# A change to a kernel

A Trainium2 kernel in raw Bass. Each change is traced through the code before it is run; then its result is given, and at the end why.

## The inputs

From the reference program:

~~~python
D_MODEL = 1024
BATCH = 1
SEQ = 512
DEPTH = 2
DEC_BATCH = 8
DEC_SEQ = 4
PAST_LEN = 2048
PAGE_SIZE = 128
HEAD_DIM = 64
NSA_W = D_MODEL // 2
GM_W = D_MODEL // 4
POOL_W = D_MODEL // 4
MIX_W = NSA_W + GM_W + POOL_W
N_HEADS = NSA_W // HEAD_DIM
N_KV_HEADS = 2
GROUP = N_HEADS // N_KV_HEADS
CMP_STRIDE = 16
CMP_LEN = 2 * CMP_STRIDE
CMP_HID = HEAD_DIM
SLC_BLOCK = 64
SLC_TOPK = 16
WINDOW = 512
WIN_QB = 128
SLC_QC = 32
FORCE_SCORE = 1.0e4
ROPE_THETA = 10000.0
SCALE = HEAD_DIM ** -0.5
GM_HEADS = GM_W // HEAD_DIM
GM_CHUNK = 128
POOL_GROUPS = 4
POOL_GW = POOL_W // POOL_GROUPS
POOL_WINDOWS = (2, 4, 8, 16)
POOL_HIST = max(POOL_WINDOWS) - 1
D_FF = 256 * ((8 * D_MODEL // 3 + 255) // 256)
ALPHA = (2 * DEPTH) ** 0.25
BETA = (8 * DEPTH) ** -0.25
LN_EPS = 1e-5
Q_W = N_HEADS * HEAD_DIM
KV_W = 2 * N_KV_HEADS * HEAD_DIM
GATE_W = 3 * N_HEADS
N_IN = SPLITS[-1] + POOL_W
kernel_name = 'nsa_gmlp_pool_hybrid_step'
~~~

The reference program's inputs, by name, type and shape:

~~~text
x_prompt: float32 [1, 512, 1024]
x_sample: float32 [8, 4, 1024]
cache_kv_cmp: float32 [2, 160, 128, 2, 2, 64]
cache_kv_slc: float32 [2, 160, 128, 2, 2, 64]
state_kv_win: float32 [2, 8, 512, 2, 2, 64]
state_pool: float32 [2, 8, 15, 256]
page_table: int32 [8, 16]
ln_g: float32 [2, 3, 1024]
ln_b: float32 [2, 3, 1024]
ffn_w_in: float32 [2, 2, 1024, 5632]
ffn_w_out: float32 [2, 2, 2816, 1024]
w_in: float32 [2, 1024, 2072]
w_o: float32 [2, 1024, 1024]
cmp_pe: float32 [2, 2, 32, 64]
cmp_w1: float32 [2, 2, 32, 64, 64]
cmp_w2: float32 [2, 2, 64, 64]
gm_ln_g: float32 [2, 256]
gm_ln_b: float32 [2, 256]
gm_ws: float32 [2, 4, 128, 128]
gm_b: float32 [2, 4, 128]
pool_w: float32 [2, 4, 64, 64]
pool_scale: float32 [2, 256]
~~~

## The kernel

This version passes the check below. Parts that the changes do not touch are left out, as marked.

~~~python
import numpy as np
import concourse.bass as bass
from concourse import mybir
from contextlib import ExitStack
F32 = mybir.dt.float32
FR = mybir.dt.float32r
BF16 = mybir.dt.bfloat16
I32 = mybir.dt.int32
ACT = mybir.ActivationFunctionType
ALU = mybir.AluOpType
X = mybir.AxisListType.X
ds = bass.ds
P = 128
DEPTH, D, DFF = 2, 1024, 2816
TP, B, TS = 512, 8, 4
NS = B * TS
T = TP + NS
TH = T // 2
KD, KF = D // P, DFF // P
PAST, PAGE, NPG = 2048, 128, 16
HD, SCALE = 64, 64 ** -0.5
ALPHA = (2 * DEPTH) ** 0.25
EPS, NEG = 1e-5, -1e30
CW, NCH = 352, 6
PJW = CW * NCH
C_KV, C_GT, C_U, C_V, C_P = 512, 1280, 1304, 1560, 1816
NT = TP // P
ROWS = [P] * NT + [NS]
AT = dict(keys_1=0, cmp_scores=1, cmp_turn=3, cmp_turn_back=5, cmp_output=7, turn_selection=11,
          expand=13, keys_2=15, keys_3=17, win_scores=18, win_maxima=20, win_spread=22, win_values=25,
          mask_0=20, mask_1=22, slc_new=27, slc_maxima=29, slc_spread=31, slc_values=42, slc_values_1=47,
          slc_values_2=52, slc_values_3=57, slc_turn=59, turn_outputs=62)
CP_STEPS = [(0, 1), (1, 1), (0, 0), (2, 1), (1, 0), (3, 1), (2, 0), (3, 0)]
NPHYS = B * NPG * 5 // 4
LOT = 8
NW = 4
NC_S, NC_P = PAST // 16 - 1, TP // 16 - 1
NTOP = 13
WINS = (2, 4, 8, 16)
NWI, NWO, NCR = 50, 22, 18
# ... lines 41 to 56 left out
def at(l, per_layer, n):
    return l * per_layer + n
def build(nc, x_in, wi, wo, cmp_t, slc_k, slc_v, win_k, win_v, win_rows, hist_rows, table, par, consts, tri,
          o_x, o_cmp_p, o_cmp_s, o_slc_p, o_slc_s, o_win_p, o_win_s, o_pool_p, o_pool_s, o_gv):
    ctx = ExitStack()
    sb = lambda n, s, d=F32: ctx.enter_context(nc.sbuf_tensor(n, s, d))
    sem = lambda n: ctx.enter_context(nc.semaphore(n))
    with ctx:
# ... lines 65 to 72 left out
        WI = sb("WI", [P, 2, 16, P])
        at_wo = -(-nc.sbuf_base // 32) * 32
        WO = sb("WO", [P, 2, KF * P])
# ... lines 76 to 85 left out
        wi_hi = over("wi_hi", [P, 2, 16, P], FR, offset=at_m)
# ... lines 87 to 91 left out
        wi_lo = over("wi_lo", [P, 2, 16, P], FR, offset=at_wi)
        wo_lo = over("wo_lo", [P, 2, KF * P], FR, offset=at_wo)
        xs_flat = over("xs", [P, 2 * KD * T + P - NS], FR, offset=at_m + 4 * XS)
        xs = xs_flat[:, 0:2 * KD * T].rearrange("p (a k t) -> p a k t", a=2, k=KD)
# ... lines 96 to 104 left out
        PS = ctx.enter_context(nc.psum_tensor("PS", [P, 8, 512], F32))
# ... lines 106 to 116 left out
        WOF = WO[:, :, :].rearrange("p a n -> p (a n)")
# ... lines 118 to 125 left out
        W0 = WI[:, 0, :, :].rearrange("p k n -> p (k n)")
# ... lines 127 to 151 left out
        w1 = WI[:, 0, :, :]
        expand = WI[0:32, 1, :, :]
        w2 = prm("w2", HD).rearrange("p (c d) -> p c d", c=2)
        x_loaded, par_loaded, tab_loaded = sem("x_loaded"), sem("par_loaded"), sem("tab_loaded")
        con_loaded = sem("con_loaded")
        wi_full = [sem("wi_full0"), sem("wi_full1")]
        wo_full = [sem("wo_full0"), sem("wo_full1")]
        cr_full = [sem("cr_full0"), sem("cr_full1")]
        wi_done, wo_done, cr_freed = sem("wi_done"), sem("wo_done"), sem("cr_freed")
        sil_ready, gu_freed = sem("sil_ready"), sem("gu_freed")
        y_ready, y_added, sq_ready = sem("y_ready"), sem("y_added"), sem("sq_ready")
        sums_ready, stats_ready, var_ready, std_ready = (sem("sums_ready"), sem("stats_ready"), sem("var_ready"),
                                                         sem("std_ready"))
        xn_ready, x_ready = sem("xn_ready"), sem("x_ready")
# ... lines 166 to 183 left out
        wi_rounded, wi_split = sem("wi_rounded"), sem("wi_split")
        wo_rounded, wo_split = sem("wo_rounded"), sem("wo_split")
        h_rounded, h_split = sem("h_rounded"), sem("h_split")
        x_split, first_split = sem("x_split"), sem("first_split")
        waited = sem("waited")
        def own(eng):
            eng.sem_inc(waited, 1)
# ... lines 191 to 193 left out
        def _(sp):
            def load_wi(l, s, p):
                sp.wait_ge(wi_done, at(l, NWI, s + 1))
                sp.dma_start(WI[:, p, :, :], wi[ds(l * NWI + s, 1), :, :].rearrange("o p (k n) -> p (o k) n", k=16)
                             ).then_inc(wi_full[p], 16)
            def load_wo(l, s, p):
                sp.wait_ge(wo_done, at(l, NWO, s + 1))
                sp.dma_start(WO[:, p, :], wo[ds(l * NWO + s, 1), :, :].rearrange("o p n -> p (o n)")
                             ).then_inc(wo_full[p], 16)
            def ffn_in(l, bi):
                with sp.Fori(0, KF // 2) as i:
                    for p in range(2):
                        load_wi(l, bi + 2 * i + p, p)
            def ffn_out(l, bo):
                with sp.Fori(0, KD // 2) as i:
                    for p in range(2):
                        load_wo(l, bo + 2 * i + p, p)
            def load_pages(l, first, n, src, p, width):
                with sp.Fori(0, n // LOT) as g:
                    pages = nc.values_load_multi_w_load_instructions(
                        pt_sb[0:1, ds(first + LOT * g, LOT)], engines=[mybir.EngineType.SP],
                        min_val=0, max_val=NPHYS - 1)[1]
                    for j, page in enumerate(pages):
                        sp.dma_start(CR[:, p, ds((LOT * g + j) * width, width)],
                                     src[ds(l * NPHYS + page, 1), :, :].rearrange("o p n -> p (o n)")
                                     ).then_inc(cr_full[p], 16)
            sp.dma_start(pt_sb[:, :], table).then_inc(tab_loaded, 16)
            sp.dma_start(C[:, :], consts).then_inc(con_loaded, 16)
            sp.dma_start(TRI[:, :, :], tri).then_inc(con_loaded, 16)
            sp.dma_start(x[:, :, :], x_in).then_inc(x_loaded, 16)
            sp.wait_ge(tab_loaded, 16)
            own(sp)
            with sp.Fori(0, DEPTH) as l:
                ffn_in(l, 0)
                load_wi(l, KF, 0)
                load_wi(l, KF + 1, 1)
                sp.wait_ge(wi_done, at(l, NWI, KF + 2))
                own(sp)
                with sp.Fori(0, B // 2) as i:
                    for p in range(2):
                        b = 2 * i + p
                        load_wo(l, b, p)
                        sp.wait_ge(cr_freed, at(l, NCR, b + 1))
                        own(sp)
                        load_pages(l, b * NPG, NPG, cmp_t, p, 256)
                with sp.Fori(0, NCH // 2) as i:
                    for p in range(2):
                        load_wo(l, KD + 2 * i + p, p)
                sp.wait_ge(wo_done, at(l, NWO, KD + NCH + 2))
                own(sp)
                def load_pairs(first, src):
                    with sp.Fori(0, B // 4) as i:
                        for p in range(2):
                            sp.wait_ge(cr_freed, at(l, NCR, first + 1 + 2 * i + p))
                            own(sp)
                            load_pages(l, (2 * i + p) * 2 * NPG, 2 * NPG, src, p, 128)
                load_pairs(B, slc_k)
                for p, src in ((0, win_k), (1, win_v)):
                    sp.wait_ge(cr_freed, at(l, NCR, B + 4 + p + 1))
                    sp.dma_start(CR[:, p, :], src[ds(l, 1), :, :].rearrange("o p n -> p (o n)")
                                 ).then_inc(cr_full[p], 16)
                load_pairs(B + 6, slc_v)
                with sp.Fori(0, 2) as i:
                    for p in range(2):
                        load_wi(l, KF + 2 + 2 * i + p, p)
                ffn_in(l, KF + 6)
                ffn_out(l, KD + NCH)
            sp.wait_ge(x_ready, 24 * DEPTH + 8 + 1)
            sp.dma_start(o_x, x[:, :, :]).then_inc(out_stored, 16)
            sp.wait_ge(out_stored, 16)
        @block.gpsimd
        def _(pool):
            nc.gpsimd.memset(Qblk[:, :, :, :, :], 0.0)
            nc.gpsimd.memset(gmv[:, :, :], 1.0)
            nc.gpsimd.memset(pad, 0.0)
            pool.drain()
            nc.gpsimd.tensor_tensor(xs_flat[:, 2 * KD * T:2 * KD * T + P - NS], pad, pad, ALU.subtract)
            pool.drain().then_inc(set_up, 1)
            def low_wo(n, p):
                pool.wait_ge(wo_rounded, n)
                nc.gpsimd.tensor_tensor(wo_lo[:, p, :], WO[:, p, :], wo_hi[p][:, :].bitcast(F32),
                                        ALU.subtract).then_inc(wo_split, 1)
            def low_x(n):
                for k in range(KD):
                    pool.wait_ge(x_ready, n + k)
                    nc.gpsimd.tensor_tensor(xs[:, 1, k, :], x[:, k, :], xs[:, 0, k, :].bitcast(F32),
                                            ALU.subtract).then_inc(x_split, 1)
            low_x(2)
            with pool.Fori(0, DEPTH) as l:
                pool.wait_ge(x_ready, at(l, 24, 8 + 1))
                own(pool)
                pool.dma_start(PR[:, :], par[ds(l, 1), :, :].rearrange("o p n -> p (o n)")).then_inc(par_loaded, 16)
                low_wo(at(l, NCH + KD, 1), 0)
                low_x(at(l, 24, 8 + 2))
                low_wo(at(l, NCH + KD, 2), 1)
                with pool.Fori(0, NCH // 2 - 1) as i:
# ... lines 290 to 292 left out
                own(pool)
# ... lines 294 to 302 left out
                own(pool)
# ... lines 304 to 306 left out
                                   pj[:, 0:NT, c0:c0 + 256]).then_inc(stored, 16)
                    if os is not None:
                        pool.dma_start(lw(os, "o s n -> (o s) n"), pj[0:NS, NT, c0:c0 + 256]).then_inc(stored, 16)
                    else:
                        pool.dma_start(ows[:, 508:512, :], pj[0:NS, NT, c0:c0 + 256]).then_inc(stored, 16)
                pool.wait_ge(gv_ready, at(l, 1, 1))
                own(pool)
                pool.dma_start(lw(o_gv, "o s n -> (o s) n"), pj[0:NS, NT, C_V:C_V + 256]).then_inc(stored, 16)
                pool.wait_ge(wi_rounded, at(l, 2 * KF, KF + 1))
                nc.gpsimd.tensor_tensor(wi_lo[:, 0, :, :], WI[:, 0, :, :], wi_hi[:, 0, :, :].bitcast(F32),
                                        ALU.subtract).then_inc(first_split, 1)
                low_x(at(l, 24, 16 + 2))
                with pool.Fori(0, KD // 2) as i:
                    for p in range(2):
                        low_wo(at(l, NCH + KD, NCH + p + 1) + 2 * i, p)
                low_x(at(l, 24, 24 + 2))
            pool.wait_ge(stored, 16 * 11 * DEPTH)
        @block.tensor
        def _(pe):
            def mm(out, lhsT, rhs, start, stop):
                return nc.tensor.matmul(out, lhsT, rhs, start=start, stop=stop, skip_group_check=True)
            def three(out, ws, xk, first, last):
                for n, (i, j) in enumerate(((0, 0), (0, 1), (1, 0))):
                    r = mm(out, ws[i], xk[j], first and n == 0, last and n == 2)
                return r
            def ffn_in(l, f, bi, x_at):
                def item(n, p, first=False):
                    if first:
                        pe.wait_ge(first_split, at(l, 2, f + 1))
                    else:
                        pe.wait_ge(wi_split, at(l, 2 * (KF - 1), (KF - 1) * f) + n)
                    pe.wait_ge(gu_freed, at(l, 44, 22 * f + 1) + n)
                    own(pe)
                    for k in range(KD):
                        if first:
                            pe.wait_ge(x_split, at(l, 24, x_at + k + 1))
                        for side in range(2):
                            for a in range(2):
                                last = three(PS[:, 4 * p + 2 * side + a, 0:TH],
                                             [w[:, p, 8 * side + k, :] for w in (wi_hi, wi_lo)],
                                             [xs[:, part, k, a * TH:(a + 1) * TH] for part in range(2)],
                                             k == 0, k == KD - 1)
                    last.then_inc(wi_done, 1)
                item(0, 0, True)
                item(1, 1)
                with pe.Fori(0, (KF - 2) // 4) as i:
                    for q in range(4):
                        item(4 * i + q + 2, q % 2)
            def ffn_out_3(l, bo, y0):
                def item(i, p, first=False):
                    pe.wait_ge(wo_split, at(l, NCH + KD, NCH + p + 1) + 2 * i)
                    pe.wait_ge(y_added, at(l, 24, y0 + p + 1) + 2 * i)
                    own(pe)
                    for k in range(KF):
                        n = (k >= KH[0]) + (k >= KH[1])
                        hi = h_hi[n][:, k - (0, KH[0], KH[1])[n], :]
                        if first and k % 2 == 0:
                            pe.wait_ge(h_split, at(l, KF // 2, k // 2 + 1))
                        for a in range(2):
                            last = three(PS[:, 2 * p + a, 0:TH],
                                         [w[:, k * P:(k + 1) * P] for w in (wo_hi[p], wo_lo[:, p, :])],
                                         [hi[:, a * TH:(a + 1) * TH], h_lo[:, k, a * TH:(a + 1) * TH]],
                                         k == 0, k == KF - 1)
                    last.then_inc(wo_done, 1)
                item(0, 0, True)
                item(0, 1)
                with pe.Fori(1, KD // 2) as i:
                    for p in range(2):
                        item(i, p)
            def ffn_out(l, f, bo, y0, beside=None):
                pe.wait_ge(gu_freed, at(l, 44, 22 * (f + 1) + 2))
                own(pe)
                with pe.Fori(0, KD // 2) as i:
                    for p in range(2):
                        pe.wait_ge(wo_full[p], 16 * (at(l, NWO // 2, bo // 2 + 1) + i))
                        pe.wait_ge(y_added, at(l, 24, y0 + p + 1) + 2 * i)
                        if beside:
                            beside(i, p, 0)
                        for k in range(KF):
                            for a in range(2):
                                last = mm(PS[:, 2 * p + a, 0:TH], WO[:, p, k * P:(k + 1) * P],
                                          h[:, k, a * TH:(a + 1) * TH], k == 0, k == KF - 1)
                        last.then_inc(wo_done, 1)
                        if beside:
                            beside(i, p, 1)
            def ln_stats(l, s):
                pe.wait_ge(sums_ready, at(l, 3, s + 1))
                for i, src in enumerate((ysum, qsum)):
                    for a in range(2):
                        last = mm(PS[:, 4 + 2 * i + a, 0:TH], ones, src[:, a * TH:(a + 1) * TH], True, True)
                last.then_inc(stats_ready, 1)
            def project(l):
                def product(p, t, k):
# ... lines 400 to 403 left out
                def chunk(i, p):
# ... lines 405 to 410 left out
                    pe.drain().then_inc(wo_done, 1)
                pe.wait_ge(wo_split, at(l, NCH + KD, 1))
                pe.wait_ge(pj_freed, at(l, 30, 5))
                own(pe)
                for k in range(KD):
                    pe.wait_ge(x_split, at(l, 24, 8 + (k + 2 if k < KD - 1 else KD)))
# ... lines 417 to 420 left out
                pe.drain().then_inc(wo_done, 1)
                chunk(0, 1)
                with pe.Fori(1, NCH // 2) as i:
                    for p in range(2):
                        chunk(i, p)
            def rows_to_cols(l):
                pe.wait_ge(pj_freed, at(l, 30, 30 + 5))
                pe.wait_ge(rope_ready, at(l, 5, 5))
                own(pe)
                for u in range(10):
                    pe.wait_ge(tr_freed, at(l, 10, u + 1))
                    if u >= 8:
                        own(pe)
# ... lines 434 to 452 left out
            def hidden(v, prompt=False):
                for j in range(8):
                    for kv in range(2 if prompt else 1):
# ... lines 456 to 462 left out
                        last = mm(out, w1[:, 8 * (v % 2) + j, :], src, j == 0 and kv == 0, j == 7)
                last.then_inc(cm_ready, 1)
            def compressed(base, v, n):
# ... lines 466 to 468 left out
                own(pe)
                if c == 0:
                    last = mm(PS[0:HD, 6, 0:2 * n], w2[:, 0, :], hb[:, :, 0:n], True, True)
                else:
                    for kv in range(2):
                        last = mm(PS[0:n, 7, kv * HD:(kv + 1) * HD], hb[:, kv, 0:n], w2[:, 1, :], True, True)
                last.then_inc(w2_ready, 1)
            def compress_pe(l):
                pe.wait_ge(wi_full[0], 16 * at(l, NWI // 2, KF // 2 + 1))
# ... lines 478 to 480 left out
                for c in range(2):
                    for a in range(2):
                        for j in range(8):
                            last = mm(PS[0:HD, 7, c:c + 1], w1[:, 8 * c + j, a * HD:(a + 1) * HD],
# ... lines 485 to 487 left out
            def compress_beside(l):
                def beside(i, p, after):
                    base = at(l, 18, 0) + 4 * i
                    if not after:
                        pe.wait_ge(cr_full[p], 16 * (at(l, CR_DMAS, NPG) + NPG * i))
                    for v in (2 * p, 2 * p + 1):
                        if after:
                            compressed(base, v, NC_S)
                        else:
                            pe.wait_ge(cm_freed, base + v + 1)
                            hidden(v)
                    if not after:
                        pe.drain().then_inc(cr_freed, 1)
                return beside
# ... lines 502 to 509 left out
            def cmp_scores(l):
                pe.wait_ge(sk_freed, at(l, 8, 4 + 2))
                own(pe)
                for b in range(B):
                    last = mm(PS[0:NC_S, 6, b * 32:(b + 1) * 32], kcT[:, b, :], Qblk[:, b, :, :, :], b == 0, True)
# ... lines 515 to 527 left out
            def cmp_output(l):
                pe.wait_ge(sm_dve, at(l, 18, 3))
                mm(PS[0:64, 7, 0:32], S[0:NC_S, 768:832], cst("selmap", NC_S), True, True)
                for b in range(B):
                    last = mm(PS[:, 5, b * 32:(b + 1) * 32], vc[0:NC_S, b, :], S[0:NC_S, 512 + b * 32:544 + b * 32],
                              b == 0, True)
                last.then_inc(sm_pe, 1)
            def turn_selection(l):
                pe.wait_ge(sm_dve, at(l, 18, 4))
                own(pe)
                nc.tensor.transpose(PS[0:32, 7, 0:64], S[0:64, 832:864], ident[0:64, 0:64]).then_inc(sm_pe, 1)
            def expand_selection(l):
                pe.wait_ge(sm_dve, at(l, 18, 5))
                pe.wait_ge(wi_full[1], 16 * at(l, NWI // 2, KF // 2 + 1))
                for c in range(NPG):
                    last = mm(PS[:, 6 + c // 8, c % 8 * 64:c % 8 * 64 + 64], expand[:, c, :], S[0:32, 864:928],
                              c % 8 == 0, True)
                last.then_inc(sm_pe, 1)
            def win_scores(l):
                pe.wait_ge(sk_freed, at(l, 8, 8 + 2))
                own(pe)
                pe.wait_ge(cr_full[0], 16 * at(l, CR_DMAS, 8 * NPG + 1))
                for b in range(B):
                    for c in range(NW):
                        mm(PS[:, 6 + b // 4, (b % 4 * NW + c) * 32:(b % 4 * NW + c + 1) * 32],
                           CR[:, 0, b * 512 + c * P:b * 512 + (c + 1) * P], Qblk[:, b, :, :, :],
                           b % 4 == 0 and c == 0, True)
                mm(PS[0:NS, 5, 0:256], knew[:, 1, :], Qblk[:, :, :, :, :], True, True).then_inc(sm_pe, 1)
# ... lines 556 to 561 left out
            def spread_maxima(l, d):
                pe.wait_ge(sm_dve, at(l, 18, d))
                mm(PS[:, 7, 0:256], ones, diag, True, True).then_inc(sm_pe, 1)
            def denominators(l, d, sums):
                pe.wait_ge(sm_dve, at(l, 18, d))
                for n, part in enumerate(sums):
                    last = mm(PS[:, 6, 0:256], ones, part, n == 0, n == len(sums) - 1)
                last.then_inc(sm_pe, 1)
            def win_values(l):
                c0 = C_KV + 512 + P
                mm(PS[:, 5, 0:256], pj[0:NS, NT, c0:c0 + P], snew, True, False)
                pe.wait_ge(cr_full[1], 16 * at(l, CR_DMAS, 8 * NPG + 1))
                pw = Rw.rearrange("p (c r) -> p c r", c=NW)
                for b in range(B):
                    for c in range(NW):
                        last = mm(PS[:, 5, b * 32:(b + 1) * 32], CR[:, 1, (b * NW + c) * P:(b * NW + c + 1) * P],
# ... lines 578 to 595 left out
            def slc_new_scores(l):
                pe.wait_ge(sm_dve, at(l, 18, 11))
                mm(PS[0:NS, 5, 0:256], knew[:, 0, :], Qblk[:, :, :, :, :], True, True).then_inc(sm_pe, 1)
            def slc_values(l, j):
# ... lines 600 to 617 left out
            def slc_turn(l):
# ... lines 619 to 624 left out
            def turn_outputs(l):
# ... lines 626 to 661 left out
            def prompt_attention(l, pieces):
                def unit(u):
                    return u // 16, u // 4 % 4, u // 2 % 2, u % 2
                def scores(u):
# ... lines 666 to 671 left out
                    mm(PS[:, u % 2, n - P:n], TRI[:, 1, :], TRI[:, 0, :], False, True).then_inc(sc_ready, 1)
# ... lines 673 to 759 left out
            def mixer_out(l):
# ... lines 761 to 763 left out
                with pe.Fori(0, 2) as i:
                    for p in range(2):
                        pe.wait_ge(wi_full[p], 16 * (at(l, NWI // 2, (KF + 2) // 2 + 1) + i))
                        for q in range(2):
                            pe.wait_ge(y_added, at(l, 24, 8 + 2 * p + q + 1) + 4 * i)
# ... lines 769 to 776 left out
            pe.sem_inc(wo_done, 2)
            pe.sem_inc(cr_freed, 2)
            pe.wait_ge(con_loaded, 32)
            pe.wait_ge(x_loaded, 16)
            pe.wait_ge(set_up, 1)
            own(pe)
            with pe.Fori(0, DEPTH) as l:
# ... lines 784 to 791 left out
                prompt_attention(l, {
# ... lines 793 to 795 left out
                    AT["expand"]: lambda: expand_selection(l),
                    AT["keys_2"]: lambda: slc_scores(l, 2), AT["keys_3"]: lambda: slc_scores(l, 3),
                    AT["win_scores"]: lambda: win_scores(l), AT["win_maxima"]: lambda: turn_maxima(l, 7),
                    AT["win_spread"]: lambda: spread_maxima(l, 8),
                    AT["win_values"]: lambda: (denominators(l, 9, [colx]), win_values(l)),
                    AT["slc_new"]: lambda: slc_new_scores(l), AT["slc_maxima"]: lambda: turn_maxima(l, 12),
                    AT["slc_spread"]: lambda: spread_maxima(l, 13),
                    AT["slc_values"]: lambda: (denominators(l, 14, quarter_sums), slc_values(l, 0)),
                    AT["slc_values_1"]: lambda: slc_values(l, 1), AT["slc_values_2"]: lambda: slc_values(l, 2),
                    AT["slc_values_3"]: lambda: slc_values(l, 3), AT["slc_turn"]: lambda: slc_turn(l),
                    AT["turn_outputs"]: lambda: turn_outputs(l)})
# ... lines 807 to 812 left out
                ffn_in(l, 1, KF + 6, 16)
# ... lines 814 to 816 left out
        def _(act):
            def af(out, in_, func, **kw):
                return nc.scalar.activation(out, in_, func, **kw)
            def round_wi(l, bi, p, i):
                act.wait_ge(wi_full[p], 16 * (at(l, NWI // 2, bi // 2 + 1) + i))
                af(wi_hi[:, p, :, :], WI[:, p, :, :], ACT.Copy).then_inc(wi_rounded, 1)
            def round_wo(l, bo, p, i):
                act.wait_ge(wo_full[p], 16 * (at(l, NWO // 2, bo // 2 + 1) + i))
                af(wo_hi[p][:, :], WO[:, p, :], ACT.Copy).then_inc(wo_rounded, 1)
            def ffn_in(l, f, bi):
                def silu(i, p):
                    act.wait_ge(wi_done, at(l, NWI, (KF + 6) * f + p + 3) + 2 * i)
                    act.wait_ge(gu_freed, at(l, 44, 22 * f + p + 1) + 2 * i)
                    af(sil[:, p, :, :], PS[:, 4 * p:4 * p + 2, 0:TH], ACT.Silu).then_inc(sil_ready, 1)
                with act.Fori(0, KF // 2 - 1) as i:
                    for p in range(2):
                        silu(i, p)
                        round_wi(l, bi, p, i + 1)
                silu(KF // 2 - 1, 0)
                if f == 1:
                    round_wo(l, KD + NCH, 0, 0)
                silu(KF // 2 - 1, 1)
            def round_h(l):
                with act.Fori(0, KH[0] // 2) as i:
# ... lines 841 to 849 left out
            def squares_3(l):
                def square(i, p):
                    act.wait_ge(y_added, at(l, 24, 16 + p + 3) + 2 * i)
                    af(sq, x[:, ds(2 * i + p, 1), :].rearrange("p o t -> p (o t)"), ACT.Square).then_inc(sq_ready, 1)
                with act.Fori(0, KD // 2 - 1) as i:
# ... lines 855 to 859 left out
            def squares(l, s, beside=None):
                with act.Fori(0, KD // 2) as i:
                    for p in range(2):
                        if beside:
                            beside(i, p)
                        act.wait_ge(y_added, at(l, 24, 8 * s + p + 3) + 2 * i)
                        af(sq, x[:, ds(2 * i + p, 1), :].rearrange("p o t -> p (o t)"), ACT.Square)\
                            .then_inc(sq_ready, 1)
            def ln(l, s):
# ... lines 869 to 871 left out
                for k in range(KD):
                    act.wait_ge(xn_ready, at(l, 24, 8 * s + k + 1))
                    af(xs[:, 0, k, :], x[:, k, :], ACT.Identity, bias=lnp[:, s, 1, k:k + 1],
                       scale=lnp[:, s, 0, k:k + 1])
                    act.drain()
                    af(x[:, k, :], x[:, k, :], ACT.Identity, bias=lnp[:, s, 1, k:k + 1],
                       scale=lnp[:, s, 0, k:k + 1]).then_inc(x_ready, 1)
            def project(l):
# ... lines 880 to 885 left out
                with act.Fori(0, NCH // 2 - 1) as i:
# ... lines 887 to 906 left out
            def compress_beside(l):
                def beside(i, p):
                    for v in (2 * p, 2 * p + 1):
                        gelu(at(l, 18, 0) + 4 * i, v, NC_S)
                return beside
# ... lines 912 to 937 left out
            def prompt_attention(l):
# ... lines 939 to 946 left out
                for u in range(64 + 3):
# ... lines 948 to 956 left out
                    for j, name in ((1, "keys_1"), (2, "keys_2"), (3, "keys_3")):
# ... lines 958 to 961 left out
                    if u == AT["win_spread"] + 1:
                        cols_exp(l, Rw, 3)
                    if u - AT["slc_spread"] - 2 in range(4):
                        slc_exp(l, u - AT["slc_spread"] - 2)
            def pooling(l):
                for g in range(4):
                    act.wait_ge(pl_ready, at(l, 4, g + 1))
                    for a in range(2):
                        last = af(cat[g % 2 * HD:g % 2 * HD + HD, 6 + g // 2, a * TH:(a + 1) * TH],
                                  PS[0:HD, (7, 4)[a], 0:TH], ACT.Copy, scale=prm("ps", HD)[:, g:g + 1])
                    last.then_inc(pl_done, 1)
            act.sem_inc(hid_ready, 1)
            act.sem_inc(x_ready, 1)
            act.sem_inc(sk_freed, 2)
            act.wait_ge(x_loaded, 16)
            for k in range(KD):
                af(xs[:, 0, k, :], x[:, k, :], ACT.Copy).then_inc(x_ready, 1)
            with act.Fori(0, DEPTH) as l:
                round_wi(l, 0, 0, 0)
                round_wi(l, 0, 1, 0)
                ffn_in(l, 0, 0)
                compress_pe(l)
                squares(l, 0, compress_beside(l))
                round_wo(l, KD, 0, 0)
                ln(l, 0)
                round_wo(l, KD, 1, 0)
                project(l)
# ... lines 989 to 995 left out
                pooling(l)
                squares(l, 1)
                round_wi(l, KF + 6, 0, 0)
                ln(l, 1)
                round_wi(l, KF + 6, 1, 0)
                ffn_in(l, 1, KF + 6)
                round_h(l)
                squares_3(l)
                ln(l, 2)
        @block.vector
        def _(dve):
            V = nc.vector
            def settle():
                dve.drain()
            def tt(out, a, b, op):
                return V.tensor_tensor(out, a, b, op)
            def ffn_in(l, f):
                def low_wi(n, p, done):
                    dve.wait_ge(wi_rounded, at(l, 2 * KF, KF * f + 1) + n)
                    tt(wi_lo[:, p, :, :], WI[:, p, :, :], wi_hi[:, p, :, :].bitcast(F32), ALU.subtract)\
                        .then_inc(done, 1)
                def product(i, p):
                    dve.wait_ge(sil_ready, at(l, 44, 22 * f + p + 1) + 2 * i)
                    V.scalar_tensor_tensor(h[:, ds(2 * i + p, 1), :].rearrange("p o (a t) -> p (o a) t", a=2),
                                           sil[:, p, :, :], 0.5, PS[:, 4 * p + 2:4 * p + 4, 0:TH],
                                           ALU.mult, ALU.mult).then_inc(gu_freed, 1)
                if f == 0:
                    low_wi(0, 0, first_split)
                low_wi(1, 1, wi_split)
                with dve.Fori(0, KF // 2 - 1) as i:
                    for p in range(2):
                        product(i, p)
                        low_wi(2 * i + p + 2, p, wi_split)
                for p in range(2):
                    product(KF // 2 - 1, p)
            def low_h(l):
                with dve.Fori(0, KH[0] // 2) as i:
                    dve.wait_ge(h_rounded, at(l, KF // 2, 1) + i)
                    tt(h_lo[:, ds(2 * i, 2), :], h[:, ds(2 * i, 2), :], h_hi[0][:, ds(2 * i, 2), :].bitcast(F32),
                       ALU.subtract).then_inc(h_split, 1)
                for n, k in ((1, KH[0]), (1, KH[0] + 2), (2, KH[1])):
                    dve.wait_ge(h_rounded, at(l, KF // 2, k // 2 + 1))
                    o = k - KH[n - 1]
                    tt(h_lo[:, k:k + 2, :], h[:, k:k + 2, :], h_hi[n][:, o:o + 2, :].bitcast(F32), ALU.subtract)\
                        .then_inc(h_split, 1)
            def add_y(l, s, beside=None):
# ... lines 1042 to 1044 left out
                with dve.Fori(0, KD // 2) as i:
                    for p in range(2):
                        if beside:
                            beside(i, p, 0)
                        if s == 1:
                            dve.wait_ge(y_ready, at(l, KD, p + 1) + 2 * i)
                        else:
                            dve.wait_ge(wo_done, at(l, NWO, (KD + NCH) * (s // 2) + p + 3) + 2 * i)
                        xk = x[:, ds(2 * i + p, 1), :].rearrange("p o t -> p (o t)")
                        V.scalar_tensor_tensor(xk.rearrange("p (a t) -> p a t", a=2),
                                               xk.rearrange("p (a t) -> p a t", a=2), ALPHA,
                                               PS[:, 2 * p:2 * p + 2, 0:TH], ALU.mult, ALU.add)
                        dve.drain().then_inc(y_added, 1)
# ... lines 1058 to 1060 left out
                        if beside:
                            beside(i, p, 1)
                        settle()
                dve.sem_inc(sums_ready, 1)
            def ln(l, s):
                h2 = lambda a: a.rearrange("p (a t) -> p a t", a=2)
                dve.wait_ge(stats_ready, at(l, 3, s + 1))
                V.tensor_scalar(h2(mu), PS[:, 4:6, 0:TH], 1.0 / D, None, ALU.mult)
# ... lines 1069 to 1071 left out
                V.scalar_tensor_tensor(h2(rs), PS[:, 6:8, 0:TH], 1.0 / D, h2(rs), ALU.mult, ALU.subtract)\
# ... lines 1073 to 1075 left out
                for k in range(KD):
                    tt(x[:, k, :], x[:, k, :], mu, ALU.subtract)
                    settle()
                    tt(x[:, k, :], x[:, k, :], rs, ALU.mult).then_inc(xn_ready, 1)
            def rope(l):
                dve.wait_ge(pj_freed, at(l, 30, 5 * -(-C_GT // CW) + 5))
                for t in range(5):
# ... lines 1083 to 1096 left out
                    for src, o, n in parts:
                        a = ta[:, o:o + n * HD].rearrange("p (n a d) -> p n a d", n=n, a=2)
                        b = tb[:, o:o + n * HD].rearrange("p (n a d) -> p n a d", n=n, a=2)
                        tt(src[:, :, 0, :], a[:, :, 0, :], b[:, :, 1, :], ALU.subtract)
                        last = tt(src[:, :, 1, :], a[:, :, 1, :], b[:, :, 0, :], ALU.add)
                    last.then_inc(rope_ready, 1)
            def gv_norm(l):
# ... lines 1104 to 1120 left out
                for t in range(5):
                    r = ROWS[t]
                    v = pj[0:r, t, C_V:C_V + 256]
                    V.tensor_scalar(v, v, gmv[0:r, t, 0:1], grs[0:r, t:t + 1], ALU.subtract, ALU.mult)
# ... lines 1125 to 1179 left out
            def compress_beside(l):
                def beside(i, p, after):
                    for v in (2 * p, 2 * p + 1):
                        if after:
                            compressed(at(l, 18, 0) + 4 * i, v, NC_S, 2 * i + p)
                        else:
                            hidden_sum(at(l, 18, 0) + 4 * i, v, P, True)
                return beside
# ... lines 1188 to 1287 left out
            def win_scores(l):
# ... lines 1289 to 1305 left out
            def mask_keys(l, half):
                dve.wait_ge(sk_freed, at(l, 8, 8 + 2))
                own(dve)
# ... lines 1309 to 1319 left out
            def slc_less_maxima(l, n):
                if n == 0:
# ... lines 1322 to 1324 left out
                    tt(snew, snew, rden[0:NS, :], ALU.subtract)
                sr = R[:, n * 1024:(n + 1) * 1024].rearrange("p (c r) -> p c r", c=4)
                tt(sr, sr, rden.rearrange("p (o r) -> p o r", o=1).to_broadcast([P, 4, 256]), ALU.subtract)
# ... lines 1328 to 1365 left out
            def prompt_compressed(l):
# ... lines 1367 to 1380 left out
                tt(sc, sc, mb(), ALU.subtract)
# ... lines 1382 to 1471 left out
                    V.tensor_copy(cat[:, 4 + k, TP:T], PS[:, 3 - 2 * k, 0:NS])
                    dve.drain().then_inc(ct_done, 1)
            for s, n in ((gu_freed, 2), (y_added, 2), (pj_freed, 5), (tr_freed, 2), (cm_freed, 2), (kc_ready, 2)):
                dve.sem_inc(s, n)
            dve.wait_ge(con_loaded, 32)
            dve.wait_ge(x_loaded, 16)
            dve.wait_ge(set_up, 1)
            own(dve)
            with dve.Fori(0, DEPTH) as l:
                ffn_in(l, 0)
                add_y(l, 0, compress_beside(l))
                ln(l, 0)
                rope(l)
                rows_to_cols(l)
                gv_norm(l)
                compress_prompt(l)
                prompt_compressed(l)
                prompt_attention(l, {
# ... lines 1490 to 1492 left out
                    AT["turn_selection"] + 1: lambda: selection(l), AT["expand"] + 1: lambda: selection_mask(l),
                    AT["win_scores"] + 1: lambda: win_scores(l), AT["win_maxima"] + 1: lambda: on_diagonal(l, 8),
                    AT["win_spread"] + 1: lambda: less_maxima(l, Rw, NW, 9),
                    AT["win_values"]: lambda: col_sums(l, Rw, NW, 3), AT["win_values"] + 1: lambda: win_output(l),
                    AT["mask_0"]: lambda: mask_keys(l, 0), AT["mask_1"]: lambda: mask_keys(l, 1),
                    AT["slc_new"] + 1: lambda: slc_new_scores(l), AT["slc_maxima"] + 1: lambda: on_diagonal(l, 13),
                    AT["slc_spread"] + 1: lambda: slc_less_maxima(l, 0),
                    AT["slc_spread"] + 2: lambda: slc_less_maxima(l, 1),
                    AT["slc_spread"] + 3: lambda: (slc_less_maxima(l, 2), slc_sums(l, 0)),
                    AT["slc_spread"] + 4: lambda: (slc_less_maxima(l, 3), slc_sums(l, 1)),
                    AT["slc_spread"] + 5: lambda: slc_sums(l, 2), AT["slc_spread"] + 6: lambda: slc_sums(l, 3),
                    AT["slc_values"] + 1: lambda: reciprocals(l, 15),
                    AT["slc_values_3"] + 1: lambda: slc_copy(l), AT["slc_turn"] + 1: lambda: slc_output(l), AT["turn_outputs"] + 1: lambda: sample_merge(l)})
# ... lines 1506 to 1512 left out
                own(dve)
                ffn_in(l, 1)
# ... lines 1515 to 1517 left out
def constants():
    f = np.float32
    c = np.zeros((P, NCONST), f)
    def put(n, a):
        o, w = CONST[n]
        a = np.asarray(a, f).reshape(a.shape[0], -1)
# ... lines 1524 to 1555 left out
def kernel(**inputs):
# ... lines 1557 to 1561 left out
    L = DEPTH
    tok = np.concatenate([a["x_prompt"].reshape(TP, D), a["x_sample"].reshape(NS, D)])
    arr = {"x_in": tok.T.reshape(KD, P, T).transpose(1, 0, 2)}
    wi = np.zeros((L, NWI, P, 16, P), f)
    win = a["ffn_w_in"].reshape(L, 2, KD, P, 2, KF, P).transpose(0, 1, 5, 3, 4, 2, 6).reshape(L, 2, KF, P, 16, P)
    wi[:, 0:KF], wi[:, KF + 6:] = win[:, 0], win[:, 1]
    wi[:, KF] = a["cmp_w1"].reshape(L, 2, 2, 8, 2, HD, HD).transpose(0, 4, 5, 1, 3, 2, 6).reshape(L, P, 16, P)
    for b in range(32):
        wi[:, KF + 1, b, b // 2, b % 2 * 64:b % 2 * 64 + 64] = 1.0
    order = np.arange(D)
    order[:512] = np.arange(512).reshape(2, 4, HD).transpose(1, 0, 2).reshape(-1)
    wi[:, KF + 2:KF + 6] = a["w_o"][:, order].reshape(L, KD, P, 4, 2, P).transpose(0, 3, 2, 4, 1, 5).reshape(L, 4, P, 16, P)
    arr["wi"] = wi.reshape(L * NWI, P, 2048)
    wo = np.zeros((L, NWO, P, KF * P), f)
    wout = a["ffn_w_out"].reshape(L, 2, KF, P, KD, P).transpose(0, 1, 4, 3, 2, 5).reshape(L, 2, KD, P, KF * P)
    wo[:, 0:KD], wo[:, KD + NCH:] = wout[:, 0], wout[:, 1]
    wm = np.zeros((L, D, PJW), f)
    wm[:, :, :a["w_in"].shape[2]] = a["w_in"]
    wm[:, :, :512] = a["w_in"][:, :, order[:512]]
    wo[:, KD:KD + NCH] = wm.reshape(L, KD, P, NCH, CW).transpose(0, 3, 2, 1, 4).reshape(L, NCH, P, KF * P)
    arr["wo"] = wo.reshape(L * NWO, P, KF * P)
    npg = a["cache_kv_cmp"].shape[1]
    arr["cmp_t"] = a["cache_kv_cmp"].reshape(L, npg, 8, 8, 2, 2, 2, HD).transpose(0, 1, 4, 7, 5, 3, 6, 2)\
        .reshape(L * npg, P, 256)
    slc = a["cache_kv_slc"].reshape(L * npg, PAGE, 2, P)
    arr["slc_k"] = slc[:, :, 0].transpose(0, 2, 1)
    arr["slc_v"] = slc[:, :, 1]
    wst = a["state_kv_win"].reshape(L, B, 512, 2, P)
    arr["win_k"] = wst[:, :, :, 0].transpose(0, 3, 1, 2).reshape(L, P, 4096)
    arr["win_v"] = wst[:, :, :, 1].reshape(L, B * NW, P, P).transpose(0, 2, 1, 3).reshape(L, P, 4096)
    arr["win_rows"] = wst.reshape(L, B, 512, 256)
    arr["hist_rows"] = a["state_pool"]
    arr["table"] = a["page_table"].reshape(1, B * NPG).astype(np.int32)
    par = np.zeros((L, P, NPAR), f)
    def put(n, v):
        o, w = PAR[n]
        par[:, :v.shape[1], o:o + w] = v.reshape(L, v.shape[1], w)
    put("ln", np.stack([a["ln_g"], a["ln_b"]], 2).reshape(L, 3, 2, KD, P).transpose(0, 4, 1, 2, 3))
    put("gmgb", np.broadcast_to(np.concatenate([a["gm_ln_g"], a["gm_ln_b"]], 1)[:, None], (L, P, 512)))
    put("ws", a["gm_ws"].transpose(0, 3, 1, 2))
    put("gmb", a["gm_b"].transpose(0, 2, 1))
    wss = np.zeros((L, B, TS, 4, B, TS), f)
    for b in range(B):
        wss[:, b, :, :, b, :] = a["gm_ws"][:, :, :TS, :TS].transpose(0, 3, 1, 2)
    put("wss", wss.reshape(L, NS, P))
    put("gmbs", np.tile(a["gm_b"][:, :, :TS].transpose(0, 2, 1), (1, B, 1)))
    put("pw", a["pool_w"].transpose(0, 2, 1, 3))
    put("ps", a["pool_scale"].reshape(L, 4, HD).transpose(0, 2, 1))
    put("w2", a["cmp_w2"].transpose(0, 2, 1, 3))
    put("pe", a["cmp_pe"].reshape(L, 2, 2, 8, 2, HD).transpose(0, 4, 5, 1, 2, 3).reshape(L, P, 32))
    put("hist", a["state_pool"].reshape(L, B * 15, 256))
    arr["par"] = par
    arr["consts"] = constants()
    q = np.arange(P)
    arr["tri"] = np.stack([np.where(q[None] > q[:, None], NEG, 0.0), np.eye(P)], 1).astype(ml_dtypes.bfloat16)
    outs = {"o_x": (P, KD, T), "o_cmp_p": (L, TP, 256), "o_cmp_s": (L, NS, 256), "o_slc_p": (L, TP, 256),
            "o_slc_s": (L, NS, 256), "o_win_p": (L, TP, 256), "o_win_s": (L, B, 512, 256),
            "o_pool_p": (L, 15, 256), "o_pool_s": (L, B, 15, 256), "o_gv": (L, NS, 256)}
    nc = _bacc.Bacc("TRN2", target_bir_lowering=False, num_devices=1)
    arrays, aps = {}, {}
    for n, v in arr.items():
# ... lines 1623 to 1630 left out
    y = o["o_x"].transpose(1, 0, 2).reshape(D, T).T
    kv = lambda n, b, s: o[n].reshape(L, b, s, 2, 2, HD)
    return (y[:TP].reshape(1, TP, D), y[TP:].reshape(B, TS, D), kv("o_cmp_p", 1, TP), kv("o_cmp_s", B, TS),
            kv("o_slc_p", 1, TP), kv("o_slc_s", B, TS), kv("o_win_p", 1, TP), kv("o_win_s", B, 512),
            o["o_pool_p"].reshape(L, 1, 15, 256), o["o_pool_s"], o["o_gv"].reshape(L, B, TS, 256))
~~~

## The check

Each version is built for the chip and then run in the instruction-level simulator with its race detector on. The run must end, and the outputs must be finite and agree with the reference within bounds. A version can fail by a data race, a semaphore race, a deadlock, NaN or inf, wrong values, a read of memory that it has not written, or a refusal by the build. The simulator fills memory that was never written with NaN and refuses most reads of bytes that still belong to an earlier tile. The race detector takes semaphore waits and drains, with what follows from them, as order. Queue order serves between TensorE's matmuls and transposes, except in the row-tile case below; on another engine it does not order a compute instruction's write after an earlier compute instruction's read, whatever the distance. It also counts as data races, when nothing orders them, two engines on one PSUM bank and 32-partition quadrant, reads included; two matmuls from different row tiles of one tiling mode into one bank and quadrant; and two Pool instructions in which different Q7 cores both read or both write the same 16 partitions, the cores being counted from each operand's start partition. A wait on an engine's compute instruction covers its earlier compute instructions. Most reads of SBUF or PSUM bytes last written under another tensor's name are refused, padding included.

## Change 1, to the kernel above

~~~diff
--- before.py
+++ after.py
@@ -27,9 +27,9 @@
 NT = TP // P
 ROWS = [P] * NT + [NS]
 AT = dict(keys_1=0, cmp_scores=1, cmp_turn=3, cmp_turn_back=5, cmp_output=7, turn_selection=11,
-          expand=13, keys_2=15, keys_3=17, win_scores=18, win_maxima=20, win_spread=22, win_values=25,
-          mask_0=20, mask_1=22, slc_new=27, slc_maxima=29, slc_spread=31, slc_values=42, slc_values_1=47,
-          slc_values_2=52, slc_values_3=57, slc_turn=59, turn_outputs=62)
+          expand=13, keys_2=15, keys_3=17, win_scores=18, win_maxima=19, win_spread=21, win_values=23,
+          mask_0=24, mask_1=25, slc_new=25, slc_maxima=27, slc_spread=29, slc_values=37, slc_values_1=44,
+          slc_values_2=50, slc_values_3=56, slc_turn=59, turn_outputs=62)
 CP_STEPS = [(0, 1), (1, 1), (0, 0), (2, 1), (1, 0), (3, 1), (2, 0), (3, 0)]
 NPHYS = B * NPG * 5 // 4
 LOT = 8
~~~

### Trace

1. The diff has one hunk, in `AT`. win_maxima goes 20→19, win_spread 22→21, win_values 25→23, mask_0 20→24, mask_1 22→25, slc_new 27→25, slc_maxima 29→27, slc_spread 31→29, slc_values 42→37, _1 47→44, _2 52→50, _3 57→56. It touches the positions of side work in `prompt_attention` on TensorE, ScalarE and VectorE, and with them `sm_dve`, `sm_pe`, `sk_freed`, PSUM banks 5 to 7, and R, `Rw` and `snew`. No shape, tensor or allocation changes.

2. The positions are keys of Python dict literals, so equal keys would keep only the later value. Does the TensorE dict have two equal keys? Its printed keys from expand onward are 13, 15, 17, 18, 19, 21, 23, 25, 27, 29, 37, 44, 50, 56, 59, 62. The earlier positions in `AT` are 0, 1, 3, 5, 7, 11. All are distinct, so every TensorE piece is still emitted, and in the same relative order.

3. The printed VectorE keys are: turn_selection+1 = 12, expand+1 = 14, win_scores+1 = 19, win_maxima+1 = 20, win_spread+1 = 22, win_values = 23, win_values+1 = 24, mask_0 = 24, mask_1 = 25, slc_new+1 = 26, slc_maxima+1 = 28, slc_spread+1 to +6 = 30 to 35, slc_values+1 = 38, slc_values_3+1 = 57, slc_turn+1 = 60, turn_outputs+1 = 63. The value 24 occurs twice.

4. The two entries are `AT["win_values"] + 1: lambda: win_output(l)` and, on the next line, `AT["mask_0"]: lambda: mask_keys(l, 0)`. The later one replaces the earlier. Thus `win_output` is never called in either layer, and `mask_keys(l, 0)` runs in its place. Before the change the keys were 26 and 20, with 19, 21, 23, 25, 28 around them, so nothing collided.

5. What did `win_output` supply? Its body is left out, so its share is counted from the waits. TensorE waits on `sm_dve` at `turn_maxima(l, 7)` (by its argument), `spread_maxima(l, 8)`, `denominators(l, 9, [colx])`, then `slc_new_scores` with `pe.wait_ge(sm_dve, at(l, 18, 11))`, then 12, 13 and 14. In layer 0 these are the plain values 7 to 14.

6. The VectorE pieces map as follows: `win_scores` gives 7, `on_diagonal` at old position 21 gives 8, and `col_sums` at old position 25 gives 9. Between that and TensorE's old position 27 the only VectorE piece was `win_output` at 26. The wait at 11 therefore needs two increments past 9.

7. Could `mask_keys` give them? In the old order mask_0 at 20 stood between `win_scores` (19) and `on_diagonal` (21). An increment there would have made the value 8 before `on_diagonal` had run, while `spread_maxima(l, 8)` reads `diag`. The numbering leaves no room for it. The 10 and 11 belong to `win_output`.

8. The new version in layer 0: TensorE at u = 23 passes `denominators` at 9 and runs `win_values` into bank 5. VectorE at u = 24 runs `mask_keys`, and at 25 the other half. TensorE at u = 25 waits for `sm_dve` ≥ 11 with the value at 9. VectorE at 26 enters `slc_new_scores`, which handles the bank 5 scores that TensorE's `.then_inc(sm_pe, 1)` announces. TensorE has not issued that matmul, so neither side moves.

9. Is there another source of `sm_dve`? The VectorE start-up list of `sem_inc` names gu_freed, y_added, pj_freed, tr_freed, cm_freed and kc_ready, without `sm_dve`. No printed line on another engine raises it. The omitted bodies are not visible, but the name and the numbering point to VectorE alone.

10. Do the moved masks race? `mask_keys` waits `dve.wait_ge(sk_freed, at(l, 8, 8 + 2))`, and its operand lines are left out. Both halves still precede `slc_less_maxima` at 30. The ScalarE calls key on `AT["win_spread"] + 1` = 22 and on u−31 in range(4), that is 31 to 34, one place after each `slc_less_maxima`. They use comparisons, so a collision cannot drop them.

11. The slc_values pieces at 37, 44, 50 and 56 come after `slc_sums` at 35, and `slc_copy` at 57 follows `slc_values_3`. Their order is unchanged.

12. Ranking: the dropped `win_output` is certain, since it is settled while the program is built. Its missing increments should stop TensorE at u = 25 of layer 0, before any output is compared. Wrong values would need the count to be met otherwise, and a race over bank 5 would need TensorE to get past that wait. The forecast is a deadlock.

Verdict before the run: it deadlocks (chance of passing: 3 in 100).

### Result

The version deadlocked.

~~~text
DeadlockException: Deadlock detected!
simulate(): machine quiescent with 11 timeline(s) still parked — deadlock:
  Core 0: DVE waits for PE, PE waits for DVE.
  The program has branches, so an instruction said to be still to come may never run.
  Core 0: DVE is stuck at I-8907 (TensorReduce, kernel.py:1411): sc_ready (Sem151) is 26 and must be >= 27. PE I-3818 (Matmult, kernel.py:327) adds 1 on each pass of its loop, and PE is stuck in that loop at I-4339; 63 more instructions would add to it.
  Core 0: PE is stuck at I-4339 (Matmult, kernel.py:327): sm_dve (Sem142) is 9 and must be >= 11. DVE I-8534 (TensorCopy, kernel.py:1236) adds 1 on each pass of its loop, and DVE is stuck in that loop at I-8907; 14 more instructions would add to it.
  Core 0: PL is stuck at I-1913 (TensorTensor, kernel.py:316): wi_rounded (Sem170) is 22 and must be >= 23. ACT I-6567 (Activation, kernel.py:819) adds 1 on each pass of its loop, and ACT is stuck in that loop at I-7245; 7 more instructions would add to it.
  Core 0: ACT is stuck at I-7245 (EventSemaphore, just before kernel.py:819): nm_ready (Sem152) is 26 and must be >= 27. DVE I-8510 (TensorScalarPtr, kernel.py:1413) adds 1 on each pass of its loop, and DVE is stuck in that loop at I-8907; 63 more instructions would add to it.
  Core 0: SP is
~~~

## Trying a fix

Step 4 found it: key 24 held both pieces, so `win_output` vanished. The message's `sm_dve` 9, needing 11, is PE's wait in `slc_new_scores`. The repair needs a free VectorE key for `mask_0` before `slc_new + 1` = 26; 21 is free among printed keys.

~~~diff
--- before.py
+++ after.py
@@ -29,5 +29,5 @@
 AT = dict(keys_1=0, cmp_scores=1, cmp_turn=3, cmp_turn_back=5, cmp_output=7, turn_selection=11,
           expand=13, keys_2=15, keys_3=17, win_scores=18, win_maxima=19, win_spread=21, win_values=23,
-          mask_0=24, mask_1=25, slc_new=25, slc_maxima=27, slc_spread=29, slc_values=37, slc_values_1=44,
+          mask_0=21, mask_1=25, slc_new=25, slc_maxima=27, slc_spread=29, slc_values=37, slc_values_1=44,
           slc_values_2=50, slc_values_3=56, slc_turn=59, turn_outputs=62)
 CP_STEPS = [(0, 1), (1, 1), (0, 0), (2, 1), (1, 0), (3, 1), (2, 0), (3, 0)]
~~~

With `mask_0` at 21, `win_output` returns at 24 and supplies the counts that PE needs at 25. The mask falls between `on_diagonal` and `less_maxima`, where `mask_1` ran in the passing version. Left-out dict entries might use 21, and `mask_1` at 25 now follows `win_output`, so an operand shared in left-out lines could be stale or raced. The earlier `slc_values` positions are untested too. Passing is still the likelier outcome. Chance of passing: 80 in 100.

The patched version passed the check.

The patched version passed, though it was not run on a chip. The patch cures the fault: `win_output` has key 24 to itself and is emitted again, with no wait added or loosened. It gives up the later place of `mask_0`, 21 against the 24 that the change chose; the other moved positions stay. That the increments come from `win_output` is still inferred, since its body is left out. That `mask_0` needs a key before 26 also rests on left-out bodies; the printed lines do not show that bound. The printed keys show no other duplicate.

## Why change 1 failed

By Python's rule a dict literal keeps one value per key, the later one, and says nothing. The wait of another engine is emitted all the same and still needs the increments of the lost piece. Before the change the computed VectorE keys of these two pieces, 26 and 20, were distinct, and only that protected them.

On a chip the same wait could not be satisfied. The Trainium skill's page on debugging hangs lists an unsatisfiable semaphore wait as a cause of hangs. Not run there.

The trace in hindsight. The forecast was right, by the real cause. Steps 3 and 4 decided it, and steps 5, 6 and 8 fixed the value 9 against 11.

Step 8 is false in "VectorE at 26 enters `slc_new_scores`": DVE is parked at a TensorReduce that needs `sc_ready` 27 and finds 26, likely in the attention work of unit 26.

Step 7 tests only mask_0 and not mask_1 before saying "The 10 and 11 belong to `win_output`". That step, the increments per piece in step 6 and the sole-source claim in step 9 rest on left-out bodies. The message settles that the count stops at 9 and names a DVE instruction that adds to it; it does not name the engines of the 14 others. The patched version's pass, with `win_output` emitted again, agrees with step 7's conclusion.

To carry over. When a change moves schedule positions that serve as computed keys of a dict literal, evaluate every key, offsets included, for each engine's dict and look for duplicates. For a dropped entry, list the waits on other engines that counted on its increments, and the readers of what it would have written.
